# A change to a kernel

A Trainium2 kernel in raw Bass. Each change is traced through the code before it is run; then its result is given, and at the end why.

## The inputs

From the reference program:

~~~python
D_MODEL = 2048
BATCH = 1
SEQ = 512
DEPTH = 1
N_MIXERS = 3
HEAD_DIM = 64
N_HEADS = D_MODEL // HEAD_DIM
BRANCH = N_HEADS * HEAD_DIM
N_KV_A = N_HEADS // 8
KV_A = N_KV_A * HEAD_DIM
WINDOW = 128
BLOCK = 128
NORM_EPS = 1e-6
NEG = -1e30
A_COLS = BRANCH + 2 * KV_A + BRANCH
B_COLS = 4 * BRANCH
C_COLS = 4 * BRANCH + N_HEADS
DEPTH_2 = 2
MEM_TOKENS = 256
EPS = 1e-6
ROPE_THETA = 10000.0
Q_BLOCK = 128
MLA_HEADS = D_MODEL // 256
QK_NOPE_DIM = 128
QK_ROPE_DIM = 64
QK_HEAD_DIM = QK_NOPE_DIM + QK_ROPE_DIM
V_HEAD_DIM = 128
Q_LORA_RANK = D_MODEL // 4
KV_LORA_RANK = D_MODEL // 8
MLA_WIDTH = MLA_HEADS * V_HEAD_DIM
CONV_WIDTH = D_MODEL // 4
CONV_K = 3
MEM_HEADS = 4
MEM_HEAD_DIM = D_MODEL // 16
MEM_WIDTH = MEM_HEADS * MEM_HEAD_DIM
MIX_WIDTH = MLA_WIDTH + CONV_WIDTH + MEM_WIDTH
IN_SPLITS = (Q_LORA_RANK, KV_LORA_RANK, QK_ROPE_DIM, CONV_WIDTH, CONV_WIDTH, CONV_WIDTH, MEM_WIDTH, MIX_WIDTH)
_drawn_inputs = setup_inputs
def setup_inputs(seed=0):
    out = dict(first_inputs(seed))
    for name, value in second_inputs(seed + 1).items():
        if name != "x":
            out[name + "_2"] = value
    return out
def setup_inputs(seed=0):
    import zlib
    import numpy as np
    out = dict(_drawn_inputs(seed))
    spreads = {}
    factors = {'q_norm_g_2': 8.0, 'kv_norm_g_2': 8.0, 'mem_norm_g_2': 8.0, 'post_norm_g_2': 3.068}
    for name, (base, spread) in spreads.items():
        noise = np.random.default_rng([zlib.crc32(name.encode()), seed]).standard_normal(out[name].shape)
        drawn = base * np.exp(spread * noise) if base else spread * noise
        out[name] = __import__('jax').numpy.asarray(drawn.astype(out[name].dtype))
    for name, factor in factors.items():
        out[name] = (out[name] * factor).astype(out[name].dtype)
    return out
~~~

## The kernel

This version passes the check below. Parts that the changes do not touch are left out, as marked.

~~~python
def build(nc, xT, memT, mem, pos, gains, sinks, consts, window, w1, w2, wm, out):
    from contextlib import ExitStack
    import numpy as np
    import concourse.bass as bass
    from concourse import mybir
    F32, F32R, I32 = mybir.dt.float32, mybir.dt.float32r, mybir.dt.int32
    ACT = mybir.ActivationFunctionType
    ALU = mybir.AluOpType
    AX = mybir.AxisListType
    P = 128
    D, S, MEM = 2048, 512, 256
    KT, TB, MB = D // P, S // P, MEM // P
# ... lines 13 to 18 stand in the diff
    WO, QL, KVL, KPE, CONV, QM, HEAD = 0, 16, 20, 22, 23, 35, 39
    N2 = HEAD + 3 * MLA
    QRT, KVRT = 4, 2
    UK = QRT * 256
    UV = UK + KVRT * P
    HW = (UV + KVRT * 2 * P, UV)
    MLA_SCALE, MEM_SCALE = (128 + 64) ** -0.5, P ** -0.5
    PRE1, POST, MEMG, GL, GN = 0, 16, 64, 96, 34
    PRE, QG, KVG, TAP = 0, 16, 20, 22
    IDENT, ONES, SLOPE, FREQ, PHASE, SIGN, C_COLS = 0, 128, 256, 288, 289, 290, 291
    TWO_PI, PI = float(2 * np.pi), float(np.float32(np.pi))
# ... lines 30 to 35 left out
    def chunk1(p, i=0):
        new = isinstance(i, int) and i == 0 and p < 2
        return Chunk(i * 2 + p, p % 2, i + p // 2, None if new else 2)
# ... lines 39 to 41 left out
        slot = p % 2
# ... lines 43 to 58 left out
        slot = w % XR
# ... lines 60 to 63 left out
    with ctx:
        free = [(nc.sbuf_base + 63) // 64 * 64]
        def sb(name, cols, dt=F32, at=None):
            if at is None:
                at = free[0]
                free[0] += (cols * 4 + 63) // 64 * 64
            return nc.alloc_sbuf_tensor_at(name, [P, cols], dt, offset=at)
        raw = [sb(f"raw{s}", CW) for s in range(2)]
        hi = [sb(f"hi{s}", CW, F32R) for s in range(2)]
        lo = [sb(f"lo{s}", CW, F32R) for s in range(2)]
        h_hi, h_lo = sb("h_hi", KT * S, F32R), sb("h_lo", KT * S, F32R)
        g = sb("g", KT * S)
        m0 = free[0]
        m_hi, m_lo = sb("m_hi", KT * MEM, F32R), sb("m_lo", KT * MEM, F32R)
        m1 = m0 + 4 * KT * MEM
        m_n = sb("m_n", KT * MEM, at=m0)
        raw_m = [sb(f"raw_m{s}", CW, at=m1 + 4 * CW * s) for s in range(2)]
        a0 = free[0]
        area = sb("area", 4096)
        cst = sb("cst", C_COLS)
        gn = sb("gn", GL + LAYERS * GN)
        snk = sb("snk", 2 * PAIRS)
        cs = sb("cs", S)
        kr_hi = sb("kr_hi", S, F32R)
        r_mem = sb("r_mem", MEM)
        qr = sb("qr", S, F32R, at=free[0])
# ... lines 90 to 96 stand in the diff
        x_last = sb("x_last", KT * S, at=m0)
# ... lines 98 to 104 stand in the diff
        mv, mk = sb("mv", MB * 512, at=a0 + 8192), sb("mk", MH * MEM, at=a0 + 12288)
        qn_hi, kn_hi, v = sb("qn_hi", S, F32R, at=a0), sb("kn_hi", S, F32R, at=a0 + 2048), sb("v", TB * 256, at=a0 + 4096)
        prob2 = sb("prob2", TB * S, at=a0 + 8192)
        tz, sg = sq[:, 0:S], sq[:, S:2 * S]
        cv, cg = sq[:, 0:S], sq[:, S:2 * S]
        ident, ones = cst[:, IDENT:IDENT + P], cst[:, ONES:ONES + P]
        ms, r, nt, half = st[:, 0:4], st[:, 4:8], st[:, 8:12], st[:, 12:16]
        mx, nm, ls, es, rl = (st[:, 16 + 8 * i:24 + 8 * i] for i in range(5))
        ss = st[:, 56:58]
        acc = [ctx.enter_context(nc.psum_tensor(f"acc{s}", [P, 512], F32)) for s in range(2)]
        ov = [ctx.enter_context(nc.psum_tensor(f"ov{s}", [P, 512], F32)) for s in range(2)]
        sc = ctx.enter_context(nc.psum_tensor("sc", [P, 2048], F32))
        def bank(b, n=512, off=0):
            return sc[:, 512 * b + off:512 * b + off + n]
        def tile(t, n=S):
            return slice(t * n, (t + 1) * n) if isinstance(t, int) else bass.ds(t * n, n)
        def col(c):
            return slice(c, c + 1) if isinstance(c, int) else bass.ds(c, 1)
        def sem(name):
            return ctx.enter_context(nc.semaphore(name))
        loaded = [sem("loaded0"), sem("loaded1")]
        consts_in, pos_in, gains_in, window_in = (sem(f"{n}_in") for n in ("consts", "pos", "gains", "window"))
        x_in = [sem(f"x_in{c}") for c in range(4)]
        memrows_in, memory_in, residual_in = sem("memrows_in"), sem("memory_in"), [sem(f"residual_in{n}") for n in range(XR)]
        x_last_in = [sem(f"x_last_in{c}") for c in range(4)]
        x_stored, stored, out_stored = sem("x_stored"), sem("residual_stored"), sem("out_stored")
        waited = sem("waited")
        hi_done, lo_done, chunk_done = sem("hi_done"), sem("lo_done"), sem("chunk_done")
        evacuated = [sem("evacuated0"), sem("evacuated1")]
        squared, added, sums_done, ms_done, rs_done = (
            sem(n) for n in ("squared", "added", "sums_done", "ms_done", "rs_done"))
        x_squared, x_added = sem("x_squared"), sem("x_added")
        diag_done, r_done, norm_link, half_set = (sem(n) for n in ("diag_done", "r_done", "norm_link", "half_set"))
        normed_done, h_hi_done, h_even, h_odd = (sem(n) for n in ("normed", "h_hi_done", "h_even", "h_odd"))
        y_hi_done, y_done = sem("y_hi_done"), sem("y_done")
        mem_ss, r_mem_done = sem("mem_ss"), sem("r_mem_done")
        m_done, mem_chunk_done, mk_in = (sem(n) for n in ("m_done", "mem_chunk_done", "mk_in"))
# ... lines 142 to 147 stand in the diff
        turned1, pt1_act, pt1_dve, values1, tanh1, y1 = (
            sem(n) for n in ("turned1", "pt1_act", "pt1_dve", "values1", "tanh1", "y1"))
        lat_normed, lat_hi_done, lat_done = sem("lat_normed"), sem("lat_hi_done"), sem("lat_done")
        kr_link, kr_hi_done, conv_link, u_pad = (sem(n) for n in ("kr_link", "kr_hi_done", "conv_link", "u_pad"))
        scores_m, soft_m_link, shift_m, exp_m, probs_m, turned_m, ptm_done, values_m, om_done = (
            sem(n) for n in ("scores_m", "soft_m_link", "shift_m", "exp_m", "probs_m", "turned_m", "ptm_done", "values_m", "om_done"))
        qk_hi_done, rot_link, qr_hi_done, qk_done, v_done = (sem(n) for n in ("qk_hi_done", "rot_link", "qr_hi_done", "qk_done", "v_done"))
        scores2, soft2_link, shift2, exp2, probs2 = (sem(n) for n in ("scores2", "soft2_link", "shift2", "exp2", "probs2"))
        turned2, pt2_act, pt2_dve, values2, tanh2, y_a, y_b = (
            sem(n) for n in ("turned2", "pt2_act", "pt2_dve", "values2", "tanh2", "y_a", "y_b"))
        pe_from_one, dve_from_one = (scores1, values1, values2), (y1, om_done, y_a)
        block = ctx.enter_context(nc.Block())
        @block.sync
        def _(sp):
# ... lines 162 to 170 left out
            load(chunk1(0), w1[:, 0, :])
            load(chunk1(1), w1[:, 1, :])
            sp.dma_start(posi[:, :], pos.partition_broadcast(P)).then_inc(pos_in, 16)
            sp.dma_start(snk[:, :], sinks.partition_broadcast(P)).then_inc(window_in, 16)
            sp.dma_start(win[:, :], window).then_inc(window_in, 16)
            sp.dma_start(memrow0[:, :], mem[:, 0, :]).then_inc(memrows_in, 16)
            sp.dma_start(memrow1[:, :], mem[:, 1, :]).then_inc(memrows_in, 16)
            with sp.Fori(1, N1 // 2) as i:
                for j in range(2):
                    load(chunk1(j, i), w1[:, bass.ds(i * 2 + j, 1), :])
            with sp.Fori(0, LAYERS) as l:
# ... lines 182 to 193 left out
                with sp.Fori(0, (QL - 2) // 2) as i:
# ... lines 195 to 199 left out
                with sp.Fori(0, (HEAD - QL - 3) // 2) as i:
# ... lines 201 to 203 left out
                with sp.Fori(0, MLA // 2) as i:
# ... lines 205 to 208 left out
            with sp.Fori(1, KT // 2) as i:
# ... lines 210 to 212 left out
        def _(pool):
            def settle():
                pool.sem_inc(waited, 1)
# ... lines 216 to 222 left out
            def add_squares(no, tiles):
                add_first_squares(no)
                with pool.Fori(1, tiles // 2) as i:
# ... lines 226 to 232 left out
            pool.wait_ge(half_set, 1)
            for c in range(4):
                pool.wait_ge(x_in[c], 16)
            pool.dma_start(residual[:, 0, :], g[:, :]).then_inc(x_stored, 16)
            def h_lo_odd(t, count):
                pool.wait_ge(h_hi_done, count)
                pool.tensor_tensor(h_lo[:, tile(t)], htmp[:, tile(t % HT)], h_hi[:, tile(t)].bitcast(F32),
                                   ALU.subtract).then_inc(h_odd, 1)
            root(0)
            for t in range(1, KT, 2):
# ... lines 243 to 262 stand in the diff
                pool.wait_ge(x_last_in[w // 2], 16)
                pool.tensor_tensor(g[:, tile(t)], g[:, tile(t)], x_last[:, tile(t)], ALU.add).then_inc(x_odd, 1)
            with pool.Fori(0, LAYERS) as l:
                pool.wait_ge(y_hi_done, l * KT + KT)
                settle()
                pool.dma_start(area[:, :], memT).then_inc(memory_in, 16)
                add_squares(sq_no(l, POSTN), KT)
                root(norm_no(l, POSTN))
                add_squares(sq_no(l, PREN), KT)
                root(norm_no(l, PREN))
                for t in range(1, KT, 2):
# ... lines 274 to 283 left out
        def _(pe):
            def begin(c):
                pe.wait_ge(lo_done, c.n + 1)
                if c.back is not None:
                    pe.wait_ge(evacuated[c.slot], c.uses)
            def passes(to, w_hi, w_lo, x_hi, x_lo, first, last, w_moves=False):
                for n, (a, b) in enumerate(((w_hi, x_hi), (w_hi, x_lo), (w_lo, x_hi))):
                    a, b = (b, a) if w_moves else (a, b)
                    ins = pe.matmul(to, a, b, start=first and n == 0, stop=last and n == 2)
                return ins
            def k_tile(c, k, x_hi, x_lo, first, last):
                w, x = tile(k, P), tile(k)
                return passes(acc[c.slot][:, :], hi[c.slot][:, w], lo[c.slot][:, w], x_hi[:, x], x_lo[:, x], first, last)
# ... lines 297 to 319 left out
            def rows(c, at, tiles, to, x_hi, x_lo, n):
                pe.wait_ge(lo_done, c.n + 1)
                cols = CW // tiles
                for b in range(n // P):
                    for j in range(tiles):
                        w, x = tile(j, cols), slice((at + j) * n + b * P, (at + j) * n + (b + 1) * P)
                        ins = passes(to(b), hi[c.slot][:, w], lo[c.slot][:, w], x_hi[:, x], x_lo[:, x],
                                     at + j == 0, at + j == KT - 1, True)
# ... lines 328 to 333 left out
            def spread(no, to, n=S):
                pe.wait_ge(diag_done, no + 1)
                pe.matmul(to, ones, dg[:, 0:n], start=True, stop=True).then_inc(r_done, 1)
            for s in pe_from_one:
                pe.sem_inc(s, 1)
            pe.wait_ge(consts_in, 16)
            sums(x_added, ODD + 1)
            spread(0, bank(0))
            features_behind_h(chunk1(0), chunk1(1), 0)
            spread(1, ov[1][:, 0:MEM], MEM)
            for c in range(2):
                rows(chunk1(2 + c), c * KT // 2, KT // 2, lambda b: bank(b, 256), h_hi, h_lo, S)
# ... lines 346 to 357 stand in the diff
                for kb in range(TB):
                    for par in range(2):
                        for nxt in range(2):
                            b = kb + nxt
                            if b < TB:
                                src = par * 1024 + b * 256 + (1 - nxt) * P
                                ins = pe.transpose(bank(kb, P, par * 256 + nxt * P), prob1[:, src:src + P], ident)
                ins.then_inc(turned1, 1)
            def values_first(i):
                pe.wait_ge(pt1_act, i * 2 + 2)
                pe.wait_ge(pt1_dve, i * 2 + 2)
                pe.wait_ge(vcur_done, i * 2 + 2)
                pe.wait_ge(y1, i + 1)
                for par in range(2):
                    for kb in range(TB):
                        n = 256 if kb < TB - 1 else P
                        src = kb * 512 + par * 256
                        ins = pe.matmul(ov[par][:, kb * P:kb * P + n], vcur[:, tile(kb, P)], pt1[:, src:src + n],
                                        start=kb == 0, stop=kb == TB - 1, skip_group_check=True)
                ins.then_inc(values1, 1)
            def pair(i, first):
                features(chunk1(PAIR1, i), h_hi, h_lo, pause=6, meanwhile=None if first else lambda: turn_first(i - 1))
                if not first:
                    values_first(i - 1)
                scores_first(i)
                features(chunk1(PAIR1 + 1, i), h_hi, h_lo)
            pair(0, True)
            with pe.Fori(1, PAIRS) as i:
                pair(i, False)
            turn_first(PAIRS - 1)
            values_first(PAIRS - 1)
            def out_product(l):
                features(chunk2(l, WO), h_hi, h_lo, ready=lambda j: pe.wait_ge(y_done, l * KT + (j + 1)))
                features(chunk2(l, WO + 1), h_hi, h_lo)
                with pe.Fori(1, KT // 2) as i:
                    for p in range(2):
                        features(chunk2(l, WO + p, i, 2), h_hi, h_lo)
            with pe.Fori(0, LAYERS) as l:
                out_product(l)
                def memory_keys(c, to, meanwhile=None):
                    pe.wait_ge(mem_loaded[c % 2], l * (16 * MH) + 16 * (c // 2 + 1))
                    for k in range(KT):
                        if k == KT // 2 and meanwhile is not None:
                            meanwhile()
                        ins = pe.matmul(to, raw_m[c % 2][:, tile(k, P)], m_n[:, tile(k, MEM)], start=k == 0, stop=k == KT - 1)
                    ins.then_inc(mem_chunk_done, 1)
                def memory_values(c):
                    pe.wait_ge(mem_loaded[c % 2], l * (16 * MH) + 16 * ((MH + c) // 2 + 1))
                    for b in range(MB):
                        for j in range(KT // MH):
                            k = c * KT // MH + j
                            ins = pe.matmul(bank(2 + b), m_n[:, k * MEM + b * P:k * MEM + (b + 1) * P], raw_m[c % 2][:, tile(j)],
# ... lines 410 to 413 left out
                spread(norm_no(l, POSTN), bank(0))
                memory_keys(1, ov[1][:, MEM:2 * MEM])
                memory_keys(2, bank(1, MEM))
                memory_keys(3, bank(1, MEM, MEM))
# ... lines 418 to 421 left out
                spread(norm_no(l, PREN), bank(1))
# ... lines 423 to 430 left out
                spread(norm_no(l, QN), bank(0))
                features(chunk2(l, KPE), h_hi, h_lo)
                sums(added, sq_no(l, KVN) + (KVRT + 2))
                with pe.Fori(0, CT // 2) as i:
                    for j in range(6):
                        features(chunk2(l, CONV + j, i, 6), h_hi, h_lo)
                spread(norm_no(l, KVN), bank(1))
                def scores_mem(c):
                    ch = chunk2(l, QM + c)
                    pe.wait_ge(evacuated[ch.slot], ch.uses + 1)
                    for b in range(TB):
                        ins = pe.matmul(bank(b, MEM), qm[:, (c % 2) * S + b * P:(c % 2) * S + (b + 1) * P], mk[:, tile(c, MEM)],
                                        start=True, stop=True)
                    ins.then_inc(scores_m, 1)
                def turn_mem(c):
                    pe.wait_ge(probs_m, l * MH + (c + 1))
                    for b in range(TB):
                        for k in range(MB):
                            ins = pe.transpose(bank(b, P, k * P), prob_m[:, b * MEM + k * P:b * MEM + (k + 1) * P], ident)
# ... lines 450 to 465 left out
                def project(c, j, free_banks):
                    begin(c)
                    w_hi, w_lo = hi[c.slot], lo[c.slot]
                    def product(to, at, x, first, last, w_moves=False):
                        w = slice(at, at + (2 * P if w_moves else P))
                        return passes(to, w_hi[:, w], w_lo[:, w], m_hi[:, x], m_lo[:, x], first, last, w_moves)
                    for k in range(QRT):
                        product(acc[c.slot][:, :], k * 256, tile(KVRT + k), k == 0, k == QRT - 1)
# ... lines 474 to 476 left out
                    for k in range(QRT):
                        ins = product(bank(0), k * 256 + P, tile(KVRT + k), k == 0, k == QRT - 1)
                    for b in range(TB if j == 0 else 0):
                        for k in range(KVRT):
                            ins = product(bank(1 + b // 2, 2 * P, b % 2 * 2 * P), UV + k * 2 * P,
                                          slice(k * S + b * P, k * S + (b + 1) * P), k == 0, k == KVRT - 1, True)
                    ins.then_inc(chunk_done, 1)
                def scores_head(no, i):
                    pe.wait_ge(v_done, l * (MLA // 2) + (i + 1))
                    pe.wait_ge(qk_done, no)
                    for b in range(TB):
                        q, r64 = tile(b, P), slice(0, 64)
                        passes(bank(b), qn_hi[:, q], qn_lo[:, q], kn_hi[:, :], kn_lo[:, :], True, False)
                        pe.matmul(bank(b), qr[:, q], kr_hi[:, :], start=False, stop=False)
                        ins = pe.matmul(bank(b), qr[r64, q], kr_lo[r64, :], start=False, stop=True)
                    ins.then_inc(scores2, 1)
                def turn_head(no):
                    pe.wait_ge(probs2, no)
                    for b in range(TB):
                        for k in range(TB):
                            src = b * S + k * P
                            ins = pe.transpose(bank(b, P, k * P), prob2[:, src:src + P], ident)
# ... lines 499 to 511 left out
                def head(i, j, first=False):
                    no = l * MLA + (i * 2 + (j + 1))
                    project(chunk2(l, HEAD + 3 * j, i, 6), j, end_of_memory if first else lambda: turned_read(no - 1))
                    if first:
# ... lines 516 to 525 left out
                with pe.Fori(1, MLA // 2) as i:
# ... lines 527 to 531 left out
            spread(norm_no(LAYERS, POSTN), bank(0))
        @block.scalar
        def _(act):
            def split(c):
                act.wait_ge(loaded[c.slot], (c.uses + 1) * 16)
                if c.back is not None:
                    act.wait_ge(chunk_done, c.n + (1 - c.back))
                act.activation(hi[c.slot][:, :], raw[c.slot][:, :], ACT.Copy).then_inc(hi_done, 1)
# ... lines 540 to 544 left out
            def h_hi_tile(t, count):
                act.wait_ge(normed_done, count)
                act.activation(h_hi[:, tile(t)], htmp[:, tile(t % HT)], ACT.Copy).then_inc(h_hi_done, 1)
            def y_hi_tile(t):
                act.activation(h_hi[:, tile(t)], g[:, tile(t)], ACT.Copy).then_inc(y_hi_done, 1)
# ... lines 550 to 555 left out
            split(chunk1(0))
            split(chunk1(1))
            for t in range(KT):
                h_hi_tile(t, t + 1)
            act.wait_ge(memrows_in, 32)
            for b, rows_ in enumerate((memrow0, memrow1)):
                ins = act.activation(rows_[:, :], rows_[:, :], ACT.Square, accum_out=ss[:, b:b + 1])
            ins.then_inc(mem_ss, 1)
            for c in range(2):
                ch = chunk1(c)
                split(chunk1(2 + c))
                if c == 0:
                    act.wait_ge(mem_ss, 1)
# ... lines 569 to 577 stand in the diff
            act.activation(angle[:, 0:S], angle[:, 0:S], ACT.Sin).then_inc(sin_done, 1)
            split(chunk1(PAIR1))
            multiplied(chunk1(3))
            act.activation(vall[:, :].rearrange("p (b n) -> p b n", b=TB),
                           sc[:, :].rearrange("p (b n) -> p b n", b=TB)[:, :, 0:256], ACT.Copy).then_inc(v_in, 1)
            def turned_first(i, values_count):
                act.wait_ge(turned1, i + 1)
                act.wait_ge(values1, values_count)
                for b in range(2):
                    act.activation(pt1[:, tile(b)], bank(b), ACT.Copy).then_inc(pt1_act, 1)
            def pair(i, first):
                qc, zc = chunk1(PAIR1, i), chunk1(PAIR1 + 1, i)
                split(zc)
                if not first:
# ... lines 592 to 598 stand in the diff
                    act.activation(prob1[:, tile(n, 256)], prob1[:, tile(n, 256)], ACT.Exp,
                                   bias=nm[:, n:n + 1], accum_out=ls[:, n:n + 1])
                act.activation(es, es, ACT.Exp).then_inc(exp1, 1)
                multiplied(zc)
                act.wait_ge(evacuated[zc.slot], zc.uses)
                act.activation(tz, acc[zc.slot][:, :], ACT.Tanh, scale=0.5).then_inc(tanh1, 1)
            pair(0, True)
            with act.Fori(1, PAIRS) as i:
                pair(i, False)
            turned_first(PAIRS - 1, PAIRS)
            def y_hi_tiles(nxt, last_ready):
                with act.Fori(0, KT // 2) as t:
                    y_hi_tile(t)
                split(nxt)
                with act.Fori(KT // 2, KT - 1) as t:
# ... lines 614 to 616 left out
            act.wait_ge(y1, PAIRS)
            act.wait_ge(chunk_done, N1)
            act.wait_ge(x_stored, 16)
            y_hi_tiles(chunk2(0, WO + 1), lambda: act.wait_ge(y1, PAIRS + 1))
# ... lines 621 to 623 left out
            def output_tile(l, t, slot, c, nxt):
# ... lines 625 to 627 left out
                square(acc[c.slot][:, :], t + sq_no(l, POSTN), slot)
                act.activation(g[:, tile(t)], acc[c.slot][:, :], ACT.Copy).then_inc(evacuated[c.slot], 1)
            def output(l, more):
                output_tile(l, 0, 0, chunk2(l, WO), None)
                output_tile(l, 1, 1, chunk2(l, WO + 1), chunk2(l, WO + 2))
                with act.Fori(1, KT // 2 - (not more)) as i:
# ... lines 634 to 638 left out
            with act.Fori(0, LAYERS) as l:
# ... lines 640 to 644 left out
                def memory_keys(half_, src):
                    act.wait_ge(mem_chunk_done, l * (2 * MH) + (2 * half_ + 2))
                    act.activation(mk[:, tile(half_)], src, ACT.Copy).then_inc(mk_in, 1)
# ... lines 648 to 657 left out
                memory_keys(1, bank(1))
# ... lines 659 to 661 left out
                act.activation(mv[:, :], sc[:, 1024:2048], ACT.Copy)
                def latent(p, t, sq_at):
# ... lines 664 to 667 left out
                    square(acc[c.slot][:, :], sq_at, t % 2)
                    act.activation(g[:, tile(t)], acc[c.slot][:, :], ACT.Copy).then_inc(evacuated[c.slot], 1)
                def latent_hi(t, slot, count):
                    act.wait_ge(lat_normed, count)
                    act.activation(m_hi[:, tile(t)], htmp[:, tile(slot)], ACT.Copy).then_inc(lat_hi_done, 1)
# ... lines 673 to 681 left out
                for n in range(2):
                    ins = act.activation(kr_hi[64 * n:64 * n + 64, :], rot[0:64, :], ACT.Copy)
                ins.then_inc(kr_hi_done, 1)
                act.wait_ge(added, sq_no(l, KVN) + (KVRT + 2))
                with act.Fori(0, CT // 2) as i:
                    for j in range(2):
# ... lines 688 to 691 left out
                        act.wait_ge(evacuated[before.slot], before.uses + 1)
                        act.activation(cg, acc[c.slot][:, :], ACT.Copy).then_inc(evacuated[c.slot], 1)
# ... lines 694 to 698 left out
                def turned_mem(c):
                    act.wait_ge(turned_m, l * MH + (c + 1))
                    for b in range(TB):
                        ins = act.activation(ptm[:, :].rearrange("p (k q) -> p k q", k=MB)[:, :, tile(b, P)],
                                             bank(b, MEM).rearrange("p (k q) -> p k q", k=MB), ACT.Copy)
                    ins.then_inc(ptm_done, 1)
                for c in range(MH):
                    ch = chunk2(l, QM + c)
# ... lines 707 to 709 left out
                    multiplied(ch)
                    act.activation(qm[:, tile(c % 2)], acc[ch.slot][:, :], ACT.Copy).then_inc(evacuated[ch.slot], 1)
                    act.wait_ge(shift_m, l * MH + (c + 1))
                    for b in range(TB):
                        ins = act.activation(prob_m[:, tile(b, MEM)], bank(b, MEM), ACT.Exp, scale=MEM_SCALE,
                                             bias=nm[:, b:b + 1], accum_out=ls[:, b:b + 1])
                    ins.then_inc(exp_m, 1)
                def head(i, j, first=False, last=False):
# ... lines 718 to 720 left out
                    if first:
                        turned_mem(MH - 1)
                    multiplied(hc)
                    act.activation(kn_hi[:, :], ov[1][:, :], ACT.Copy)
                    act.activation(qn_hi[:, :], acc[hc.slot][:, :], ACT.Copy).then_inc(qk_hi_done, 1)
                    act.wait_ge(rot_link, no * 3)
                    act.activation(qr[0:64, :], rot[0:64, :], ACT.Copy).then_inc(qr_hi_done, 1)
                    if j == 0:
                        if first:
                            act.wait_ge(values_m, l * MH + MH)
                        act.wait_ge(values2, no)
                        act.activation(v[:, :], sc[:, 512:512 + TB * 256], ACT.Copy).then_inc(v_done, 1)
# ... lines 733 to 735 left out
                    act.wait_ge(evacuated[before.slot], before.uses + 1)
                    act.activation(tz, acc[ga.slot][:, :], ACT.Tanh, scale=0.5).then_inc(tanh2, 1)
# ... lines 738 to 740 left out
                    for b in range(TB):
                        ins = act.activation(prob2[:, tile(b)], bank(b), ACT.Exp, scale=MLA_SCALE,
# ... lines 743 to 745 left out
                    act.wait_ge(evacuated[ga.slot], ga.uses + 1)
                    act.activation(tz, acc[gb.slot][:, :], ACT.Tanh, scale=0.5).then_inc(tanh2, 1)
                    act.wait_ge(turned2, no)
                    for b in range(2):
                        act.activation(prob2[:, :].rearrange("p (k q) -> p k q", k=TB)[:, :, tile(b, P)],
                                       bank(b).rearrange("p (k q) -> p k q", k=TB), ACT.Copy).then_inc(pt2_act, 1)
                head(0, 0, first=True)
                head(0, 1)
                with act.Fori(1, MLA // 2 - 1) as i:
# ... lines 755 to 773 left out
        def _(dve):
            def split(c):
                dve.wait_ge(hi_done, c.n + 1)
                dve.tensor_tensor(lo[c.slot][:, :], raw[c.slot][:, :], hi[c.slot][:, :].bitcast(F32),
                                  ALU.subtract).then_inc(lo_done, 1)
            class Links:
                def __init__(self, sem_, start):
                    self.sem, self.start, self.n = sem_, start, 0
                def then(self, ins):
                    self.n += 1
                    ins.then_inc(self.sem, 1)
                    dve.wait_ge(self.sem, self.start + self.n)
            def norm(no, features_, sums_, n=TB):
                link = Links(norm_link, no * 4)
                dve.tensor_scalar(ms[:, 0:n], sums_, 1.0 / features_, EPS, ALU.mult, ALU.add).then_inc(ms_done, 1)
                dve.wait_ge(rs_done, no + 1)
                link.then(dve.tensor_tensor(nt[:, 0:n], r[:, 0:n], r[:, 0:n], ALU.mult))
                link.then(dve.tensor_tensor(nt[:, 0:n], nt[:, 0:n], ms[:, 0:n], ALU.mult))
                link.then(dve.tensor_scalar(nt[:, 0:n], nt[:, 0:n], -0.5, 1.5, ALU.mult, ALU.add))
                link.then(dve.tensor_tensor(r[:, 0:n], r[:, 0:n], nt[:, 0:n], ALU.mult))
                for b in range(n):
                    ins = dve.tensor_scalar(dg[:, tile(b, P)], ident, r[:, b:b + 1], None, ALU.mult)
# ... lines 796 to 799 left out
            def normed(to, src, gain, r_b):
                return dve.scalar_tensor_tensor(to, src, gain, r_b, ALU.mult, ALU.mult)
# ... lines 802 to 813 left out
            split(chunk1(0))
            def h_tiles(gain, r_b, before, half_before, splits=None):
                def lo_even(t):
                    dve.wait_ge(h_hi_done, before + (t + 1))
                    dve.tensor_tensor(h_lo[:, tile(t)], htmp[:, tile(t % HT)], h_hi[:, tile(t)].bitcast(F32), ALU.subtract)\
# ... lines 819 to 821 left out
                        split(splits[t])
                    if t >= HT or not isinstance(before, int):
                        dve.wait_ge((h_even, h_odd)[t % 2], half_before + (max(t - HT, -1) + 2) // 2)
                    normed(htmp[:, tile(t % HT)], g[:, tile(t)], gn[:, col(gain + t)], r_b).then_inc(normed_done, 1)
                    if t >= 2 and t % 2 == 0:
                        lo_even(t - 2)
                lo_even(KT - 2)
            dve.wait_ge(gains_in, 16)
            dve.wait_ge(r_done, 1)
            h_tiles(PRE1, bank(0), 0, 0, {4: chunk1(1)})
# ... lines 832 to 837 stand in the diff
            rope.then(dve.tensor_copy(ang, posi[:, :]))
            rope.then(dve.tensor_scalar(ang, ang, cst[:, FREQ:FREQ + 1], None, ALU.mult))
            rope.then(dve.tensor_scalar(turns[:, :], ang, 1 / TWO_PI, None, ALU.mult))
            rope.then(dve.tensor_copy(kf, turns[:, :]))
            for part in (TURN_A, TURN_B, TURN_C):
                rope.then(dve.scalar_tensor_tensor(ang, kf, -part, ang, ALU.mult, ALU.add))
            rope.then(dve.tensor_scalar(ang, ang, cst[:, PHASE:PHASE + 1], None, ALU.add))
            for op, past, turn in ((ALU.is_gt, PI, -TWO_PI), (ALU.is_lt, -PI, TWO_PI)):
                rope.then(dve.tensor_scalar(tmp, ang, past, turn, op, ALU.mult))
# ... lines 847 to 853 stand in the diff
            def softmax_first(i):
                link = Links(soft1_link, i * 5)
                dve.wait_ge(scores1, i + 2)
                for par in range(2):
                    half_ = tile(par, 1024)
                    ins = dve.scalar_tensor_tensor(prob1[:, half_], win[:, :], cst[:, col(i * 2 + (SLOPE + par))], sc[:, half_],
                                                   ALU.mult, ALU.add)
                link.then(ins)
                link.then(dve.tensor_reduce(mx, prob1[:, :].rearrange("p (n k) -> p n k", n=2 * TB), AX.X, ALU.max))
                sinks_ = [snk[:, col(i * 2 + par)] for par in range(2)]
                for par in range(2):
                    ins = dve.tensor_scalar(mx[:, tile(par, TB)], mx[:, tile(par, TB)], sinks_[par], None, ALU.max)
                link.then(ins)
                for par in range(2):
                    dve.tensor_scalar(es[:, tile(par, TB)], mx[:, tile(par, TB)], -1.0, sinks_[par], ALU.mult, ALU.add)
                dve.tensor_scalar(nm, mx, -1.0, None, ALU.mult).then_inc(shift1, 1)
# ... lines 870 to 872 left out
                for n in range(2 * TB):
                    ins = dve.tensor_scalar(prob1[:, tile(n, 256)], prob1[:, tile(n, 256)], rl[:, n:n + 1], None, ALU.mult)
                ins.then_inc(probs1, 1)
                assert link.n == 5
            def y_first(i):
                zc = chunk1(PAIR1 + 1, i)
                dve.wait_ge(values1, i + 2)
                dve.wait_ge(evacuated[zc.slot], zc.uses + 1)
                for par in range(2):
                    rows_ = slice(HD * par, HD * par + HD)
                    ins = dve.scalar_tensor_tensor(g[rows_, tile(i)], ov[par][rows_, :], 0.5, sg[rows_, :], ALU.mult, ALU.mult)
                ins.then_inc(y1, 1)
            def turned_first(i):
# ... lines 886 to 896 stand in the diff
                dve.wait_ge(tanh1, i + 1)
                dve.scalar_tensor_tensor(sg, tz, 1.0, acc[zc.slot][:, :], ALU.add, ALU.mult).then_inc(evacuated[zc.slot], 1)
            def y_lo_tile(t, count):
                dve.wait_ge(y_hi_done, count)
                dve.tensor_tensor(h_lo[:, tile(t)], g[:, tile(t)], h_hi[:, tile(t)].bitcast(F32),
                                  ALU.subtract).then_inc(y_done, 1)
            dve.wait_ge(window_in, 32)
            dve.wait_ge(x_stored, 16)
            pair(0, True)
            with dve.Fori(1, PAIRS) as i:
                pair(i, False)
            turned_first(PAIRS - 1)
            def y_lo_tiles(before, nxt, last):
                with dve.Fori(0, KT // 2) as t:
                    y_lo_tile(t, before + t + 1)
                split(nxt)
                with dve.Fori(KT // 2, KT - 1) as t:
# ... lines 914 to 916 left out
            y_lo_tiles(0, chunk2(0, WO + 1), lambda: y_first(PAIRS - 1))
# ... lines 918 to 923 left out
            def output(l, memory):
# ... lines 925 to 929 left out
                with dve.Fori(1, KT // 2 - (not memory)) as i:
# ... lines 931 to 935 left out
            def new_x(t, l):
                normed(g[:, tile(t)], g[:, tile(t)], gn[:, col(l * KT + (t + POST))], bank(0)).then_inc(scaled, 1)
# ... lines 938 to 947 left out
            with dve.Fori(0, LAYERS) as l:
                output(l, True)
                for c in (chunk2(l, QL), chunk2(l, QL + 1)):
                    dve.wait_ge(evacuated[c.slot], c.uses)
# ... lines 952 to 958 left out
                h_tiles(l * GN + (GL + PRE), bank(1), l * KT + KT, l * ODD + ODD)
                for j in range(1, QRT + 1):
                    split(chunk2(l, QL + j + 1))
                def latents(first, tiles, gain, r_b, before):
                    for n in range(tiles):
# ... lines 964 to 967 left out
                        normed(htmp[:, tile(n % 2)], g[:, tile(MLA + first + n)], gn[:, col(l * GN + (GL + gain + n))], r_b)\
                            .then_inc(lat_normed, 1)
                        dve.wait_ge(lat_hi_done, l * 6 + (before + n + 1))
                        x = tile(first + n)
                        dve.tensor_tensor(m_lo[:, x], htmp[:, tile(n % 2)], m_hi[:, x].bitcast(F32),
                                          ALU.subtract).then_inc(lat_done, 1)
# ... lines 974 to 977 left out
                for j in range(QRT):
                    c = chunk2(l, QL + j)
                    dve.wait_ge(evacuated[c.slot], c.uses + 1)
                latents(KVRT, QRT, QG, bank(0), 0)
                def rotate(src, sem_, start):
                    link = Links(sem_, start)
                    dve.tensor_tensor(rot[0:64, :], src[0:64, :], cs[0:64, :], ALU.mult).then_inc(sem_, 1)
                    link.n = 1
                    link.then(dve.tensor_tensor(dg[0:64, :], src[64:128, :], cs[64:128, :], ALU.mult))
# ... lines 987 to 989 left out
                rotate(acc[kc.slot], kr_link, l * 3)
                dve.wait_ge(kr_hi_done, l + 1)
                dve.tensor_tensor(kr_lo[0:64, :], rot[0:64, :], kr_hi[0:64, :].bitcast(F32), ALU.subtract)\
                    .then_inc(evacuated[kc.slot], 1)
# ... lines 994 to 998 left out
                with dve.Fori(0, CT // 2) as i:
                    for j in range(2):
# ... lines 1001 to 1006 left out
                        dve.wait_ge(evacuated[gc.slot], gc.uses + 1)
                        dve.tensor_tensor(u[:, 1:S + 1], acc[xi.slot][:, :], cg, ALU.mult).then_inc(evacuated[xi.slot], 1)
                        dve.wait_ge(evacuated[xi.slot], xi.uses + 1)
                        link.then(dve.tensor_scalar(cv, u[:, 0:S], taps[0], None, ALU.mult))
                        for n in (1, 2):
                            link.then(dve.scalar_tensor_tensor(cv, u[:, n:n + S], taps[n], cv, ALU.mult, ALU.add))
                        split(chunk2(l, CONV + 3 * j + 3, i, 6))
                        dve.wait_ge(chunk_done, gb.n + 1)
                        dve.tensor_tensor(g[:, tile(i * 2 + j)], acc[gb.slot][:, :], cv, ALU.mult)\
                            .then_inc(evacuated[gb.slot], 1)
                dve.wait_ge(r_done, norm_no(l, KVN) + 1)
                for j in range(KVRT):
                    c = chunk2(l, KVL + j)
                    dve.wait_ge(evacuated[c.slot], c.uses + 1)
                latents(0, KVRT, KVG, bank(1), QRT)
                banks = sc[:, :].rearrange("p (b n) -> p b n", b=TB)
                for c in range(MH):
# ... lines 1024 to 1033 left out
                    dve.tensor_scalar(nm[:, 0:TB], mx[:, 0:TB], -MEM_SCALE, None, ALU.mult).then_inc(shift_m, 1)
                    dve.wait_ge(exp_m, no)
                    link.then(dve.reciprocal(rl[:, 0:TB], ls[:, 0:TB]))
                    for b in range(TB):
                        ins = dve.tensor_scalar(prob_m[:, tile(b, MEM)], prob_m[:, tile(b, MEM)], rl[:, b:b + 1], None, ALU.mult)
                    ins.then_inc(probs_m, 1)
                def y_head(no, t):
                    dve.wait_ge(values2, no + 1)
                    dve.scalar_tensor_tensor(g[:, tile(t)], ov[0][:, :], 0.5, sg, ALU.mult, ALU.mult).then_inc(y_a, 1)
                def head(i, j, first=False, last=False):
# ... lines 1044 to 1049 left out
                    rotate(bank(0), rot_link, (no - 1) * 3)
                    dve.wait_ge(qk_hi_done, no)
                    dve.tensor_tensor(kn_lo[:, :], ov[1][:, :], kn_hi[:, :].bitcast(F32), ALU.subtract)
                    dve.tensor_tensor(qn_lo[:, :], acc[hc.slot][:, :], qn_hi[:, :].bitcast(F32), ALU.subtract)\
                        .then_inc(evacuated[hc.slot], 1)
                    dve.wait_ge(qr_hi_done, no)
                    dve.tensor_tensor(qr[64:128, :], rot[0:64, :], qr[0:64, :].bitcast(F32), ALU.subtract).then_inc(qk_done, 1)
                    split(gb)
                    if first:
# ... lines 1059 to 1063 left out
                    dve.scalar_tensor_tensor(sg, tz, 1.0, acc[ga.slot][:, :], ALU.add, ALU.mult).then_inc(evacuated[ga.slot], 1)
# ... lines 1065 to 1068 left out
                    dve.tensor_scalar(nm[:, 0:TB], mx[:, 0:TB], -MLA_SCALE, None, ALU.mult).then_inc(shift2, 1)
                    dve.wait_ge(exp2, no)
                    link.then(dve.reciprocal(rl[:, 0:TB], ls[:, 0:TB]))
                    for b in range(TB):
                        pr = prob2[:, tile(b)]
                        ins = dve.tensor_scalar(pr, pr, rl[:, b:b + 1], None, ALU.mult)
                    ins.then_inc(probs2, 1)
                    dve.wait_ge(tanh2, no * 2)
                    dve.scalar_tensor_tensor(dg[:, :], tz, 1.0, acc[gb.slot][:, :], ALU.add, ALU.mult).then_inc(evacuated[gb.slot], 1)
                    dve.wait_ge(evacuated[gb.slot], gb.uses + 1)
                    x = tile(h)
                    dve.scalar_tensor_tensor(g[:, x], g[:, x], 0.5, dg[:, :], ALU.mult, ALU.mult).then_inc(y_b, 1)
                    dve.wait_ge(turned2, no)
                    for b in range(2, TB):
                        dve.tensor_copy(prob2[:, :].rearrange("p (k q) -> p k q", k=TB)[:, :, tile(b, P)],
                                        bank(b).rearrange("p (k q) -> p k q", k=TB)).then_inc(pt2_dve, 1)
                head(0, 0, first=True)
                head(0, 1)
                with dve.Fori(1, MLA // 2 - 1) as i:
# ... lines 1088 to 1094 left out
            for c in (chunk2(LAYERS, KT), chunk2(LAYERS, KT + 1)):
                dve.wait_ge(evacuated[c.slot], c.uses)
# ... lines 1097 to 1100 left out
def kernel(**inputs):
# ... lines 1102 to 1105 left out
    P, D, S, MEM, KT = 128, 2048, 512, 256, 16
# ... lines 1107 to 1128 left out
    for l in range(2):
        wi, uq, ukv = a["w_in_2"][l], a["w_uq_2"][l], a["w_ukv_2"][l]
        col = lambda w, at: w[:, at:at + P]
# ... lines 1132 to 1159 left out
        np.eye(P, dtype=np.float32), np.ones((P, P), np.float32), np.broadcast_to(slopes, (P, 32)),
# ... lines 1161 to 1182 left out
~~~

## The check

Each version is built for the chip and then run in the instruction-level simulator with its race detector on. The run must end, and the outputs must be finite and agree with the reference within bounds. A version can fail by a data race, a semaphore race, a deadlock, NaN or inf, wrong values, a read of memory that it has not written, or a refusal by the build. The simulator fills memory that was never written with NaN and refuses most reads of bytes that still belong to an earlier tile.

## Change 1, to the kernel above

~~~diff
--- before.py
+++ after.py
@@ -13,6 +13,7 @@
     EPS = 1e-6
     CW = KT * P
     HD, PAIRS, KVH = 64, 16, 4
+    HALVES = (slice(0, HD), slice(HD, 2 * HD))
     PAIR1 = 4
     N1 = PAIR1 + 2 * PAIRS
     LAYERS, MLA, MH, CT = 2, 8, 4, 4
@@ -90,7 +91,8 @@
         sqacc, sq, dg = sb("sqacc", S), sb("sq", 2 * S), sb("dg", S)
         st = sb("st", 64)
         prob1, pt1 = sb("prob1", 2048, at=m0), sb("pt1", 2048, at=m0 + 8192)
-        kdup, vall, win = sb("kdup", KVH * S, at=m1), sb("vall", TB * 256, at=m1 + 8192), sb("win", TB * 256, at=m1 + 12288)
+        k_hi_all, vall = sb("k_hi_all", KVH * S, F32R, at=m1), sb("vall", TB * 256, at=m1 + 8192)
+        win = sb("win", TB * 256, at=m1 + 12288)
         angle, posi = sb("angle", 3 * S, at=m0), sb("posi", S, I32, at=m0 + 12288)
         turns, memrow1 = sb("turns", S, I32, at=m0 + 14336), sb("memrow1", D, at=m1 + 2048)
         memrow0, sqx = sb("memrow0", D, at=a0 + 8192), sb("sqx", 4 * S, at=a0)
@@ -98,7 +100,9 @@
         prob_m = sb("prob_m", TB * MEM, at=m0 + 12288)
         qn_lo, kn_lo = sb("qn_lo", S, F32R, at=m0 + 12288), sb("kn_lo", S, F32R, at=m0 + 14336)
         kr_lo, rot = sb("kr_lo", S, F32R, at=m1 + 12288), sb("rot", S, at=m1 + 14336)
-        kcur, vcur, q1 = sb("kcur", 640, at=a0), sb("vcur", 512, at=a0 + 2560), sb("q1", S, at=a0 + 4608)
+        k_hi, k_lo = sb("k_hi", 640, F32R, at=a0), sb("k_lo", 640, F32R, at=a0 + 2560)
+        vcur, q1 = sb("vcur", 512, at=a0 + 5120), sb("q1", 2 * S, F32R, at=a0 + 7168)
+        k_lo_all = sb("k_lo_all", 2 * S, F32R, at=a0 + 11264)
         htmp, xr = sb("htmp", HT * S, at=a0), sb("xr", 2 * XR * S, at=a0)
         u = sb("u", S + 2, at=a0 + 4096)
         qm, ptm = sb("qm", 2 * S, at=a0), sb("ptm", MB * S, at=a0 + 4096)
@@ -142,6 +146,7 @@
         mem_loaded = [sem("mem_loaded0"), sem("mem_loaded1")]
         scaled, x_new, x_odd = sem("scaled"), sem("x_new"), sem("x_odd")
         rope_link, angle_done, sin_done = sem("rope_link"), sem("angle_done"), sem("sin_done")
+        k_hi_in, q_hi_done = sem("k_hi_in"), sem("q_hi_done")
         kcur_pad, kcur_done, vcur_done, v_in = sem("kcur_pad"), sem("kcur_done"), sem("vcur_done"), sem("v_in")
         scores1, soft1_link, shift1, exp1, probs1 = (
             sem(n) for n in ("scores1", "soft1_link", "shift1", "exp1", "probs1"))
@@ -243,20 +248,24 @@
                 h_lo_odd(t, t + 1)
             root(1, MB)
             pool.wait_ge(v_in, 1)
-            pool.memset(kcur[:, 0:P], 0.0).then_inc(kcur_pad, 1)
-            pool.wait_ge(kcur_pad, 1)
-            with pool.Fori(0, KVH) as n:
-                with pool.Fori(0, PAIRS // KVH) as m:
-                    i = n * (PAIRS // KVH) + m
-                    pool.wait_ge(scores1, i + 1)
-                    settle()
-                    pool.tensor_copy(kcur[:, P:P + S], kdup[:, tile(n)]).then_inc(kcur_done, 1)
-                    pool.wait_ge(values1, i + 1)
-                    settle()
-                    for dup in range(2):
-                        pool.tensor_copy(vcur[:, :].rearrange("p (b d) -> p b d", b=TB)[:, :, dup * HD:(dup + 1) * HD],
-                                         vall[:, :].rearrange("p (b d) -> p b d", b=TB)[:, :, tile(n, HD)])\
-                            .then_inc(vcur_done, 1)
+            pool.memset(k_hi[:, 0:P], 0.0).then_inc(kcur_pad, 1)
+            pool.memset(k_lo[:, 0:P], 0.0).then_inc(kcur_pad, 1)
+            pool.wait_ge(kcur_pad, 2)
+            with pool.Fori(0, KVH // 2) as n:
+                for j in range(2):
+                    with pool.Fori(0, PAIRS // KVH) as m:
+                        i = n * (2 * PAIRS // KVH) + m + j * (PAIRS // KVH)
+                        pool.wait_ge(scores1, i + 1)
+                        settle()
+                        pool.tensor_copy(k_hi[:, P:P + S], k_hi_all[:, tile(n * 2 + j)]).then_inc(kcur_done, 1)
+                        for half_ in HALVES:
+                            pool.tensor_copy(k_lo[half_, P:P + S], k_lo_all[HALVES[j], tile(n)]).then_inc(kcur_done, 1)
+                        pool.wait_ge(values1, i + 1)
+                        settle()
+                        for half_ in HALVES:
+                            pool.tensor_copy(vcur[:, :].rearrange("p (b d) -> p b d", b=TB)[:, :, half_],
+                                             vall[:, :].rearrange("p (b d) -> p b d", b=TB)[:, :, tile(n * 2 + j, HD)])\
+                                .then_inc(vcur_done, 1)
             def add_residual(w):
                 t = 2 * w + 1
                 pool.wait_ge(scaled, LAYERS * KT + (t + 1))
@@ -346,12 +355,13 @@
             def scores_first(i):
                 c = chunk1(PAIR1, i)
                 pe.wait_ge(evacuated[c.slot], c.uses + 1)
-                pe.wait_ge(kcur_done, i + 1)
+                pe.wait_ge(kcur_done, i * 3 + 3)
                 for b in range(TB):
                     for par in range(2):
-                        rows_ = slice(HD * par, HD * par + HD)
-                        ins = pe.matmul(bank(2 * par + b // 2, 256, b % 2 * 256), q1[rows_, tile(b, P)], kcur[rows_, b * P:b * P + 256],
-                                        start=True, stop=True)
+                        to = bank(2 * par + b // 2, 256, b % 2 * 256)
+                        q, k = tile(par * TB + b, P), slice(b * P, b * P + 256)
+                        pe.matmul(to, q1[:, q], k_hi[:, k], start=True, stop=False)
+                        ins = pe.matmul(to, q1[HALVES[par], q], k_lo[HALVES[par], k], start=False, stop=True)
                 ins.then_inc(scores1, 1)
             def turn_first(i):
                 pe.wait_ge(probs1, i + 1)
@@ -569,9 +579,8 @@
                 multiplied(ch)
                 for j in range(2):
                     for half_ in range(2):
-                        ins = act.activation(kdup[HD * half_:HD * (half_ + 1), tile(2 * c + j)],
-                                             acc[ch.slot][HD * j:HD * (j + 1), :], ACT.Copy)
-                ins.then_inc(evacuated[ch.slot], 2)
+                        ins = act.activation(k_hi_all[HALVES[half_], tile(2 * c + j)], acc[ch.slot][HALVES[j], :], ACT.Copy)
+                ins.then_inc(k_hi_in, 1)
             act.wait_ge(r_done, 2)
             act.activation(r_mem[:, :], ov[1][:, 0:MEM], ACT.Copy).then_inc(r_mem_done, 1)
             act.wait_ge(angle_done, 1)
@@ -592,7 +601,9 @@
                     turned_first(i - 1, i)
                 multiplied(qc)
                 act.wait_ge(scores1, i + 1)
-                act.activation(q1[:, :], acc[qc.slot][:, :], ACT.Copy, scale=HD ** -0.5).then_inc(evacuated[qc.slot], 1)
+                for par, half_ in enumerate(HALVES):
+                    ins = act.activation(q1[half_, tile(par)], acc[qc.slot][half_, :], ACT.Copy, scale=HD ** -0.5)
+                ins.then_inc(q_hi_done, 1)
                 split(chunk1(PAIR1 + 2, i))
                 act.wait_ge(shift1, i + 1)
                 for n in range(2 * TB):
@@ -832,6 +843,14 @@
             dve.wait_ge(mem_ss, 1)
             norm(1, D, ss, MB)
             split(chunk1(2))
+            for c in range(2):
+                ch = chunk1(c)
+                dve.wait_ge(k_hi_in, c + 1)
+                for j, half_ in enumerate(HALVES):
+                    ins = dve.tensor_tensor(k_lo_all[half_, tile(c)], acc[ch.slot][half_, :],
+                                            k_hi_all[half_, tile(2 * c + j)].bitcast(F32), ALU.subtract)
+                ins.then_inc(evacuated[ch.slot], 2)
+            split(chunk1(3))
             ang, kf, tmp = (angle[:, tile(n)] for n in range(3))
             rope = Links(rope_link, 0)
             dve.wait_ge(pos_in, 16)
@@ -847,7 +866,6 @@
                 rope.then(dve.tensor_tensor(ang, ang, tmp, ALU.add))
             below_pi = float(np.nextafter(np.float32(np.pi), np.float32(0)))
             dve.tensor_scalar(ang, ang, below_pi, -below_pi, ALU.min, ALU.max).then_inc(angle_done, 1)
-            split(chunk1(3))
             dve.wait_ge(sin_done, 1)
             rope.then(dve.tensor_scalar(cs[:, :], ang, cst[:, SIGN:SIGN + 1], None, ALU.mult))
             split(chunk1(PAIR1))
@@ -886,11 +904,20 @@
                 dve.wait_ge(turned1, i + 1)
                 for b in range(2, TB):
                     dve.tensor_copy(pt1[:, tile(b)], bank(b)).then_inc(pt1_dve, 1)
+            def q_lo(i):
+                qc = chunk1(PAIR1, i)
+                dve.wait_ge(q_hi_done, i + 1)
+                for par, half_ in enumerate(HALVES):
+                    ins = dve.scalar_tensor_tensor(q1[HALVES[1 - par], tile(par)], acc[qc.slot][half_, :], HD ** -0.5,
+                                                   q1[half_, tile(par)].bitcast(F32), ALU.mult, ALU.subtract)
+                ins.then_inc(evacuated[qc.slot], 1)
             def pair(i, first):
                 zc = chunk1(PAIR1 + 1, i)
                 split(zc)
                 if not first:
                     turned_first(i - 1)
+                q_lo(i)
+                if not first:
                     y_first(i - 1)
                 split(chunk1(PAIR1 + 2, i))
                 softmax_first(i)
~~~

### Trace

1. The diff in order.
- `HALVES` is added: rows 0:64 and 64:128.
- `k_hi_all` (F32R) takes `kdup`'s bytes. `vall` and `win` keep theirs.
- `kcur` becomes `k_hi` and `k_lo`. `vcur` moves, `q1` doubles as F32R, and `k_lo_all` is new. All are in `area`.
- Semaphores `k_hi_in` and `q_hi_done` are new.
- Pool has two memsets, three K copies per pair, and nested loops.
- PE issues two matmuls per score block and waits for `i * 3 + 3`.
- ACT writes K hi and Q hi and no longer increments `evacuated`.
- DVE makes K lo and Q lo, increments `evacuated`, and does `split(chunk1(3))` earlier.

2. Bytes relative to a0. `k_hi` is 0–2560, `k_lo` 2560–5120, `vcur` 5120–7168, `q1` 7168–11264 and `k_lo_all` 11264–15360. `area` ends at 16384, so nothing overlaps among them. At m1, `k_hi_all` is 0–8192, `vall` 8192–12288 and `win` 12288–16384, as before.

3. Does `k_lo_all` clobber `memrow0` (a0+8192 to 16384) while it is live? The last use of `memrow0` is the ACT Square, and the following Square increments `mem_ss`. The Trainium skill's TensorE page calls ACT strict FIFO. DVE has `dve.wait_ge(mem_ss, 1)` before the new writes, and also `k_hi_in`, which ACT issues after both Squares. Closed.

4. Old tenants under `k_hi`, `k_lo`, `vcur` and `q1`. `htmp` and `sqx` start at a0. The HT value is left out, but `memrow0` is loaded early beside `htmp`. Pool's memsets come after `v_in`, which follows `multiplied(chunk1(3))`. Chunk 3's product comes after PE's waits for all h tiles, so the `htmp` reads are over. ACT's first `q1` write follows `multiplied(qc)` for chunk 4, later still. `memrow0`'s other bytes under `q1` were last used by ACT itself, which waits for `mem_ss` before it writes `q1`.

5. K lo on DVE. For c=0, j=0, head 0 sits in `k_hi_all[0:64, tile(0)]`, and DVE subtracts it from `acc[0][0:64]`. For c=1, j=1, head 3 is `k_hi_all[64:128, tile(3)]` against `acc[1][64:128]`, stored in `k_lo_all[64:128, tile(1)]`. Each instruction has one PSUM and one SBUF input, so neither the single-PSUM-input limit nor the two-SBUF-quadrant hazard applies. ACT finished reading that acc before `k_hi_in`, so the two engines do not meet in the bank.

6. Can the start-up order lock? DVE after `split(chunk1(2))` waits for `k_hi_in` 1 and then 2. ACT reaches 1 after `split(chunk1(2))` (chunk_done >= 1) and `multiplied(chunk1(0))`. It reaches 2 after `split(chunk1(3))` (chunk_done >= 2) and chunk 1. PE finishes chunks 0 and 1 in `features_behind_h`, using `lo_done` 2 from inside `h_tiles`. Neither needs the new DVE code. PE's `spread(1)` needs `norm(1, ...)`, already issued. DVE then does `split(chunk1(3))` with `hi_done` 4 available. ACT's later wait for `angle_done` meets DVE in the rope code, which does not wait on ACT before `sin_done`. No cycle.

7. `evacuated` counts. Chunks 0 and 1 give +2 on each slot, now from DVE. Chunk 4 has slot 0, uses 2, and `begin` waits for 2. `q_lo(0)` makes 3, and `scores_first(0)` waits uses+1 = 3. For i=7 uses is 9 and the score wait is 10. For i=15 they are 17 and 18. On slot 1, ACT waits for `zc.uses`, 2 at i=0, supplied by DVE's K subtraction. Each next increment is behind a chunk that PE began after the previous count, so no wait can be met by another increment.

8. Pool loops. n=0,j=0 gives i 0–3, n=0,j=1 gives 4–7, n=1,j=0 gives 8–11, n=1,j=1 gives 12–15. The head is n*2+j, from `k_lo_all[HALVES[j], tile(n)]`, matching step 5. `kcur_done` reaches 3 at i=0, 24 at i=7, 48 at i=15, equal to `i * 3 + 3`. Iteration i+1's copies wait for `scores1 >= i + 2`, so later copies cannot fill the count. Two pad memsets match `wait_ge(kcur_pad, 2)`.

9. Does Pool read `k_lo_all` before DVE wrote it? Pool waits for `v_in`. That needs chunk 3 done, whose `rows` waits for `lo_done` 4, and DVE increments that in `split(chunk1(3))`, now behind the K subtractions on DVE's FIFO. The moved split is therefore an ordering edge. It holds.

10. Pool copies 64 rows to the other half. The copies of one pair write disjoint rows and read nothing that Pool wrote. The skill's GPSIMD page warns of a Pool read of partitions that another core wrote in the previous Pool instruction; the source here is DVE's. The Trainium skill does not state a ban on different start partitions, and all starts are 0 or 64. The F32R memset likewise has no stated prohibition. Both leave a small build risk.

11. Score arithmetic. `q1[:, tile(0)]` holds par 0 hi in rows 0:64 and lo in 64:128. `tile(1)` holds par 1 hi in 64:128 and lo in 0:64. `q_lo` computes acc × 0.125 − hi and writes the opposite half. Against duplicated `k_hi`, the K=128 matmul gives hi·hi + lo·hi, and the K=64 one adds hi·k_lo. For b=3, par=1, q is columns 896–1024 and k is 384–640, both in range.

12. PSUM. Each 256-column group opens with `start=True` and closes before the next group starts in its bank. The second start clears bits, not data. The two K=64 row tiles for par 0 and 1 target banks 0/1 and 2/3, and a full-row matmul stands between them. No two row tiles meet in one bank.

13. `q1` hazards. ACT writes hi after `scores1 >= i + 1`, so PE's previous reads are complete. DVE's lo follows `q_hi_done` i+1. PE waits for DVE's `evacuated`, which carries both. The DVE pair of instructions reads only hi blocks and writes only lo blocks, so there is no same-engine read after write.

14. Steady-state deadlock at i=1. DVE runs `turned_first(0)` and then `q_lo(1)`. ACT's Q hi needs chunk 6 and scores(0), both reachable. PE's `values_first(0)` needs pt1 from both engines, `vcur_done` 2 and `y1 >= 1`, the initial value. Placing `q_lo` before `y_first(0)` adds no dependence on values. At i=15 `values_first(14)` needs `y1 >= 15`, given by `y_first(13)` in pair(14). The same shape holds.

15. Reuse after phase one. Pool's `area` DMA waits for `y_hi_done` KT, behind all `y1`, hence all scores and K copies.

16. Forecast. The riskiest new access is Pool's read of `k_lo_all`, closed by `split(chunk1(3))` standing after the K subtractions. `memrow0` is closed by `mem_ss`. What remains is builder acceptance of the shifted Pool copies and the F32R memset. A pass is expected.

Verdict before the run: it passes the check (chance of passing: 84 in 100).

### Result

The version was refused by the build.

~~~text
AssertionError: memset: ap has dtype dt.float32r, which MEMSET cannot write (the compiler back end fails NEFF generation with NCC_IXCG864, an ISA check); memset a float32 bitcast of the access pattern instead, ap.bitcast(dt.float32), which fills it with the constant's float32 bits (a float32r matmul truncates the low 12 mantissa bits of whatever the tile holds)
  line 1206, in kernel: build(nc, *aps, out)
  line 217, in build: @block.gpsimd
  line 251, in _: pool.memset(k_hi[:, 0:P], 0.0).then_inc(kcur_pad, 1)
~~~

## Trying a fix

The build stops at `pool.memset(k_hi[:, 0:P], 0.0)`: the access pattern has dtype float32r, which MEMSET cannot write. Step 10 named this memset only as a small build risk. The old `kcur` came from `sb` with its default F32, so its pad memset was legal. The change allocates `k_hi` and `k_lo` as F32R and clears the pad of each directly, so the next line, on `k_lo[:, 0:P]`, holds the same fault behind the first. A repair can present both pads to MEMSET as F32 while the matmuls keep their F32R operands. A bitcast at the two memsets does that, since zero has the same bits in either type. Retyping the tiles would instead disturb the high and low products that the change introduces. No other printed memset writes an F32R tile.

~~~diff
--- before.py
+++ after.py
@@ -249,6 +249,6 @@
             root(1, MB)
             pool.wait_ge(v_in, 1)
-            pool.memset(k_hi[:, 0:P], 0.0).then_inc(kcur_pad, 1)
-            pool.memset(k_lo[:, 0:P], 0.0).then_inc(kcur_pad, 1)
+            pool.memset(k_hi[:, 0:P].bitcast(F32), 0.0).then_inc(kcur_pad, 1)
+            pool.memset(k_lo[:, 0:P].bitcast(F32), 0.0).then_inc(kcur_pad, 1)
             pool.wait_ge(kcur_pad, 2)
             with pool.Fori(0, KVH // 2) as n:
~~~

Both pads are now written as F32 zeros, the form that the message itself asks for, so this refusal should go. Addresses, byte counts and the two `kcur_pad` increments stay the same, and the patch adds no wait. The remaining risk is a second fault hidden behind the early refusal: the Pool copies between different row halves, or the K=64 F32R matmuls that start at row 64. The printed counts and orderings agree, so a pass is likely. Chance of passing: 82 in 100.

The patched version failed with a data race.

~~~text
RaceCondition: Serialization hazard (Pool instruction with Q7 core 4 writing SBUF partitions 64-79 then Pool instruction with Q7 core 0 writing SBUF partitions 64-79): the earlier instruction is Pool instruction #20 and engine Pool is only synchronized with Pool instructions through #19 when the current instruction issues; two Q7 cores both reading, or both writing, the same 16 SBUF partitions at the same time can corrupt data and hang the Pool engine (seen on trn2 hardware). Make the Pool engine wait for the earlier instruction's completion before it issues the current one.
Earlier instruction:
I-521 :  PL TensorCopy out=[dt.float32r@k_hi_92_set+128:[[640, 128], [1, 512]]] in=[dt.float32r@k_hi_all_77_set:R[Pool_tmp_528][[2048, 128], [1, 512]]]  update:S[kcur_done]++1
Current instruction:
[cut]
~~~

### A second try, on top of the first

The MEMSET refusal is gone, and a race that it hid now shows. The earlier instruction, #20, is the `k_hi` copy: all 128 partitions, so core 4 writes 64-79. The text of the current one is cut. By its header it is, very likely, the `k_lo` copy into rows 64:128, where cores count from the operand's start and core 0 writes 64-79. Pool has waited only through #19. For `j` = 1 both `k_lo` copies also read from row 64, so core 0 reads what core 4 reads for `k_hi`. The full-height `vcur` copies meet the `k_lo` copies likewise, for `values1 >= i + 1` does not cover these. Step 10 weighed reads of Pool's output, but not two cores that both write, or both read, the same partitions. The repair is a completion wait at each change of core mapping; between the two `k_lo` copies the mapping never conflicts.

~~~diff
--- before.py
+++ after.py
@@ -259,6 +259,9 @@
                         settle()
                         pool.tensor_copy(k_hi[:, P:P + S], k_hi_all[:, tile(n * 2 + j)]).then_inc(kcur_done, 1)
+                        pool.wait_ge(kcur_done, i * 3 + 1)
+                        settle()
                         for half_ in HALVES:
                             pool.tensor_copy(k_lo[half_, P:P + S], k_lo_all[HALVES[j], tile(n)]).then_inc(kcur_done, 1)
+                        pool.wait_ge(kcur_done, i * 3 + 3)
                         pool.wait_ge(values1, i + 1)
                         settle()
~~~

`kcur_done` holds `i * 3` before a pair, so the waits for `i * 3 + 1` and `i * 3 + 3` count exactly its own copies, and every later increment is ordered behind them. Waiting for the `k_hi` copy on all cores also covers the previous pair's `vcur` copies. Pool waits only for its own issued work, so no cycle arises. The remaining risk is the score matmuls, which the run may not have reached. Chance of passing: 82 in 100.

The patched version passed the check.

The pass confirms that the refusal and the race are cured: the pads are cleared as float32, and the waits on `kcur_done` separate copies whose core mappings differ. The change is kept whole; only overlap between successive Pool copies is given up. No run tested either wait or the added `settle()` alone, and the second try's naming of the current instruction remains an inference. The patched version was not run on a chip. No other printed place needs either repair.

## Why change 1 failed

The rule on the pads comes from the message alone: MEMSET cannot write float32r. Before the change `kcur` had `sb`'s default `F32`, which kept the same padding legal. The truncation that the message mentions cannot alter zero, so the bitcast is a cure and silences nothing.

The second fault rests on two rules. The Trainium skill's GPSIMD page says that consecutive Pool instructions are no barrier between Q7 cores. In a Pool compute instruction the cores are counted from the operand's start partition, so an operand that starts at row 64 gives its first 16 rows to another core than a full-height operand does. Two cores may not both read, or both write, the same 16 partitions at once.

The old `kcur` and `vcur` copies covered all 128 rows from partition 0, so each core kept its own partitions and needed no wait between them. The change's 64-row copies broke that. The hazard is real on trn2, so the waits remove more than a checker's objection.

On a chip. The build refuses this version, so no program exists and nothing reaches a chip.

The trace in hindsight. Step 10 met both faults and let both go. It read silence about a float32r memset as permission and kept only "a small build risk".

The printed code gave reason to doubt the memset. The diff replaces one memset of the float32 `kcur` by two memsets of `F32R` tiles, and no other printed memset writes such a tile. Where an elementwise subtraction reads one, the code writes `.bitcast(F32)`, as `q_lo` does. That pattern does not prove the rule, but it marks the bare memsets as the weakest operands in the change.

On the copies, step 10 said that the copies of one pair write disjoint rows. That holds for the two `k_lo` copies, but the `k_hi` copy writes rows 0:128 and so shares partitions with both, in another tile. The step then asked whether Pool reads what Pool wrote, and left out two cores that both write, or both read, the same partitions. It noted that all starts are 0 or 64, but did not count which core serves rows 64-79 in each copy. That count differs between the `k_hi` copy and the `k_lo` copy into rows 64:128, and nothing printed waits between them. Step 16 is wrong in turn where it leaves only builder acceptance open: the race shows once the build accepts the memsets.

A recount confirms the trace's other numbers: the `area` offsets, `kcur_done` at 3, 24 and 48, the `evacuated` waits, and the `y1` values in step 14. The patched version keeps those totals and waits on them in Pool as well.

To carry over. When a change turns a float32 tile into float32r, check every instruction that writes it, padding memsets included, against the dtypes that instruction may write. When it also splits a full-height Pool copy into row halves, count the Q7 cores from each operand's start partition, and put a completion wait between two Pool instructions, unless one already orders them, where different cores would both read or both write the same 16 partitions, or where one core would read what another wrote.
